# A change to a kernel

A Trainium2 kernel in raw Bass. Each change is traced through the code before it is run; then its result is given, and at the end why.

## The inputs

From the reference program:

~~~python
D_MODEL = 1024
BATCH = 1
SEQ = 512
DEPTH = 1
MIX_WIDTH = D_MODEL
HGRN_WIDTH = MIX_WIDTH // 2
HGRN_HEADS = 4
HGRN_HEAD_DIM = HGRN_WIDTH // HGRN_HEADS
CONV_WIDTH = MIX_WIDTH - HGRN_WIDTH
CONV_GROUPS = 8
CONV_K = 3
FFN_CONV_K = 3
D_FF = 2816
CHUNK = 64
EPS = 1e-6
IN_COLS = 4 * HGRN_WIDTH + 3 * CONV_WIDTH
DEPTH_2 = 2
N_A_LAYERS = DEPTH_2 // 2
N_B_LAYERS = DEPTH_2 - N_A_LAYERS
POOL_WINDOWS = (2, 4, 8, 16)
N_POOL_GROUPS = len(POOL_WINDOWS)
POOL_GROUP = D_MODEL // N_POOL_GROUPS
N_HEADS = 16
QK_NOPE_DIM = 128
QK_ROPE_DIM = 64
QK_DIM = QK_NOPE_DIM + QK_ROPE_DIM
V_DIM = 128
Q_LORA_RANK = 256
KV_LORA_RANK = 128
ROPE_THETA = 10000.0
Q_BLOCK = 128
RMS_EPS = 1e-6
_drawn_inputs = setup_inputs
def setup_inputs(seed=0):
    out = dict(first_inputs(seed))
    for name, value in second_inputs(seed + 1).items():
        if name != "x":
            out[name + "_2"] = value
    return out
def setup_inputs(seed=0):
    import zlib
    import numpy as np
    out = dict(_drawn_inputs(seed))
    spreads = {}
    factors = {'ffn_pre_norm_2': 8.0,
     'mix_norm_2': 6.092,
     'ffn_post_norm_2': 8.0,
     'pool_scale_2': 5.784,
     'kv_in_norm_2': 8.0,
     'ckv_norm_2': 22.654,
     'q_lora_norm_2': 8.0,
     'final_norm_2': 8.042}
    for name, (base, spread) in spreads.items():
        noise = np.random.default_rng([zlib.crc32(name.encode()), seed]).standard_normal(out[name].shape)
        drawn = base * np.exp(spread * noise) if base else spread * noise
        out[name] = __import__('jax').numpy.asarray(drawn.astype(out[name].dtype))
    for name, factor in factors.items():
        out[name] = (out[name] * factor).astype(out[name].dtype)
    return out
~~~

## The kernel

This version passes the check below. Parts that the changes do not touch are left out, as marked.

~~~python
from contextlib import ExitStack
import concourse.bass as bass
from concourse import mybir
F32 = mybir.dt.float32
F32R = mybir.dt.float32r
BF16 = mybir.dt.bfloat16
U8 = mybir.dt.uint8
ACT = mybir.ActivationFunctionType
ALU = mybir.AluOpType
AX_X = mybir.AxisListType.X
P = 128
T = 512
# ... lines 13 to 15 left out
FT = FF // P
TC = T // P
UC = 256
UNIT = DT * UC
# ... lines 20 to 23 left out
QR = 2
EPS = 1e-6
RING = 4
LOG_EXP = "natural_log_exp_and_others"
LEVELS = [1, 2, 4, 8, 16, 32, 64]
QUARTERS = 4
# ... lines 30 to 44 left out
UB, GB = {}, {}
_u = _g = 0
for _name, _nu, _ng in PHASES:
    UB[_name], GB[_name] = _u, _g
# ... lines 49 to 56 left out
CHUNKS = [2, 3, 3, 3]
# ... lines 58 to 60 left out
HT = T // 2
# ... lines 62 to 94 left out
def build(nc, A, out):
    ctx = ExitStack()
    with ctx:
        def sb(name, shape, dt=F32, where=ctx):
            return where.enter_context(nc.sbuf_tensor(name, shape, dt))
        def sem(name):
            return ctx.enter_context(nc.semaphore(name))
        xT = sb("xT", [P, DT * T])
        raw = sb("raw", [P, 2 * UNIT])
        whi = sb("whi", [P, 2 * UNIT], F32R)
        wlo = sb("wlo", [P, 2 * UNIT], F32R)
        R = sb("R", [P, T])
        acc = sb("acc", [P, T])
        sq = sb("sq", [P, 2 * T])
        work = sb("work", [P, 6 * T])
        Tt, At, Ut = (work[:, 2 * j * T:2 * (j + 1) * T] for j in range(3))
# ... lines 111 to 123 left out
        rowsum = sb("rowsum", [P, 8])
# ... lines 125 to 205 left out
        KN = sb("KN", [P, 4 * T], F32, at)
        QN = sb("QN", [P, 4 * T], F32, at)
        VV = sb("VV", [P, TC * 512], F32, at)
        QRt = sb("QRt", [P, 2 * T], F32, at)
        Prb = sb("Prb", [P, 10 * P], F32, at)
        rope_q = sb("rope_q", [P, 2 * T], F32, at)
        ckhi = sb("ckhi", [P, T], F32R, at)
        cklo = sb("cklo", [P, T], F32R, at)
        cqhi = sb("cqhi", [P, QR * T], F32R, at)
        cqlo = sb("cqlo", [P, QR * T], F32R, at)
# ... lines 216 to 223 stand in the diff
        ring, stat, misc = banks[:RING], banks[4], banks[5]
        bank_x, bank_y, bank_d = ([banks[b] for b in pair] for pair in ((0, 3), (1, 5), (2, 6)))
        plain_banks = [[banks[0:2], banks[2:4]], [banks[5:7], [banks[7], banks[4]]]]
        first_down, later_down = (0, 1, 2, 3, 4, 5, 6, 7), (0, 1, 2, 7, 4, 3, 5, 6)
        U_BANKS = (0, 1, 2, 7), (3, 5, 6, 0)
        Z_BANKS = 4, 7, 5, 6
# ... lines 230 to 246 left out
        qrope_turned = sem("qrope_turned")
# ... lines 248 to 252 left out
        groups_done = sem("groups_done")
        evacuated = sem("evacuated")
# ... lines 255 to 275 left out
        small_root = sem("small_root")
# ... lines 277 to 309 left out
        mixed_ready = sem("mixed_ready")
        inv_loaded = sem("inv_loaded")
        small_step = sem("small_step")
# ... lines 313 to 323 stand in the diff
        exp_ready = sem("exp_ready")
        recip_ready = sem("recip_ready")
        probs_ready = sem("probs_ready")
# ... lines 327 to 331 left out
        outlo_ready = sem("outlo_ready")
# ... lines 333 to 363 left out
        def tile(t, k, n=T):
            return t[:, k * n:(k + 1) * n] if isinstance(k, int) else t[:, bass.ds(k * n, n)]
# ... lines 366 to 368 left out
        def slot(t, n, kt=DT, width=UC):
# ... lines 370 to 402 left out
        def _(sp):
# ... lines 404 to 420 left out
            for j, part in enumerate([1, 0, 5, 6, 4, 3, 2]):
# ... lines 422 to 425 left out
                if j == 0:
                    for name, n in VECTORS:
                        if COL[name]:
                            sp.dma_start(rows[COL[name]:COL[name] + n, 0:P], vector_rows(name)).then_inc(rows_loaded, 16)
                    taps = A["ffn_conv_w"].rearrange("a b (k p) -> (a b k) p", p=P)
                    sp.dma_start(rows[0:88, P:2 * P], taps[0:88]).then_inc(rows_loaded, 16)
                    sp.dma_start(rows[0:44, 2 * P:3 * P], taps[88:132]).then_inc(rows_loaded, 16)
                    for dst, name in ((wide_masks, "masks"), (wide_causal, "causal"), (perm, "perm")):
                        sp.dma_start(dst[:, :], A[name]).then_inc(consts_loaded, 16)
            def column_blocks(name, w, ksplit, unroll=False):
                nk = len(ksplit)
                for i in steps(sp, 2, unroll):
                    for b in range(2):
                        k0 = 0
                        for j, kt in enumerate(ksplit):
                            s = (b * nk + j) % 2
                            c0 = i * (2 * UC) + b * UC
                            src = w[:, k0:k0 + kt, c0:c0 + UC] if isinstance(c0, int) else \
# ... lines 444 to 456 left out
            def ffn(m, between=None):
# ... lines 458 to 460 left out
                for c, pairs in enumerate(CHUNKS):
                    kt = 2 * pairs
# ... lines 463 to 476 left out
            sp.wait_ge(m7_done, strassen_no(1, FT // 2 - 1, 1) + 1)
            sp.dma_start(inv[:, :], A["inv_count"].to_broadcast([P, 4 * 16])).then_inc(inv_loaded, 16)
# ... lines 479 to 484 left out
            def load_rope_kv():
                sp.wait_ge(down_done, group_no(3, 0, 0))
                sp.dma_start(rope_kv[:, :], A["rope"]).then_inc(rope_kv_loaded, 16)
# ... lines 488 to 494 left out
            r0, r1 = raw[:, 0:UNIT], raw[:, UNIT:UNIT + 512]
            def quarter_weights(q):
                def cols_of(t):
                    return t[:, q * 512:(q + 1) * 512] if isinstance(q, int) else t[:, bass.ds(q * 512, 512)]
                def heads(t, e0, e1):
                    return uq[:, t, q * 4:(q + 1) * 4, e0:e1] if isinstance(q, int) else \
                        uq[:, t, bass.ds(q * 4, 4), e0:e1]
                sp.wait_ge(wlo_ready[0], split_count(q * 2 + UB["attn"], 0) - 4)
                if not isinstance(q, int):
                    sp.wait_ge(keys_split, 1)
                sp.dma_start(r0[:, 0:512], cols_of(uk)).then_inc(part_loaded, 16)
                sp.dma_start(r0[:, 512:1024], cols_of(uv)).then_inc(part_loaded, 16)
                sp.dma_start(r0[:, 1024:1536].rearrange("p (h e) -> p h e", h=4),
                             heads(0, 0, NOPE)).then_inc(part_loaded, 16)
                sp.dma_start(r0[:, 1536:2048].rearrange("p (h e) -> p h e", h=4),
                             heads(1, 0, NOPE)).then_inc(raw_ready[0], 16)
                sp.wait_ge(wlo_ready[1], split_count(q * 2 + (UB["attn"] + 1), 1) - 4)
                sp.dma_start(r1[:, 0:256].rearrange("p (h e) -> p h e", h=4),
# ... lines 513 to 524 stand in the diff
            sp.dma_start(g_row[:, :], A["final_norm_2"].rearrange("(o d) -> o d", o=1).to_broadcast([P, D])
                         ).then_inc(g_row_loaded, 16)
            for c in range(TC):
                if c in (0, 2, 3):
                    sp.wait_ge(scaled_vec, (1, 0, 2, 3)[c])
                if c in (1, 3):
                    sp.wait_ge(scaled_act, (0, 1, 0, 2)[c])
                sp.dma_start(out[0, c * P:(c + 1) * P, :], ob[:, c * D:(c + 1) * D]).then_inc(stored, 16)
            sp.wait_ge(stored, 16 * TC)
        @block.gpsimd
        def _(pool):
            nc.gpsimd.memset(ones[:, :], 1.0).then_inc(ones_ready, 1)
            nc.gpsimd.memset(eps[:, :], EPS).then_inc(ones_ready, 1)
            def rope_lo(n):
                pool.wait_ge(whi_ready[1], split_count(n, 1))
                c = slice(UNIT, UNIT + 512)
                nc.gpsimd.tensor_tensor(wlo[:, c], raw[:, c], whi[:, c].bitcast(F32), ALU.subtract
                                        ).then_inc(wlo_ready[1], 4)
            def split_lo(n, s):
                pool.wait_ge(whi_ready[s], split_count(n, s))
                c = slice(s * UNIT, (s + 1) * UNIT)
                nc.gpsimd.tensor_tensor(wlo[:, c], raw[:, c], whi[:, c].bitcast(F32), ALU.subtract
                                        ).then_inc(wlo_ready[s], 4)
            def sum_squares(name, splits=()):
# ... lines 549 to 551 left out
                for k in range(1, ADDS[name] + 1):
# ... lines 553 to 558 left out
                    nc.gpsimd.tensor_tensor(acc[:, :], a0, tile(sq, k % 2), ALU.add).then_inc(acc_added, 1)
            def unit_sums(m, i, h):
# ... lines 561 to 567 left out
                nc.gpsimd.tensor_tensor(a21, a11, a21, ALU.subtract).then_inc(adds_done[h], 1)
                pool.wait_ge(adds_done[h], base + 1)
                nc.gpsimd.tensor_tensor(s2, s1, a11, ALU.subtract).then_inc(adds_done[h], 1)
                pool.wait_ge(adds_done[h], base + 3)
                nc.gpsimd.tensor_tensor(s4, a12, s2, ALU.subtract).then_inc(adds_done[h], 1)
            def ffn_sums(m):
                for pos in range(4):
                    n = 4 * (m - 1) + pos
                    t, last = t_sums[pos % 2], t_last[:, pos * HT:(pos + 1) * HT]
# ... lines 577 to 581 left out
                    nc.gpsimd.tensor_tensor(t.rearrange("p (o c) -> p o c", o=3)[:, 0::2, :], parts[:, 1::2, :],
                                            parts[:, 0:2, :], ALU.subtract).then_inc(tsum_added, 1)
                    pool.wait_ge(tsum_added, 3 * n + 1)
                    nc.gpsimd.tensor_tensor(t[:, HT:2 * HT], w[3], t[:, 0:HT], ALU.subtract).then_inc(tsum_added, 1)
                    pool.wait_ge(tsum_added, 3 * n + 2)
                    nc.gpsimd.tensor_tensor(last, w[2], t[:, HT:2 * HT], ALU.subtract).then_inc(tsum_added, 1)
# ... lines 588 to 597 left out
            for l, hs in enumerate(LEVELS):
# ... lines 599 to 603 left out
                nc.gpsimd.tensor_tensor(e[:, :, 0, :], ref, b[:, :, 0, :], ALU.subtract).then_inc(level_arg, 1)
                nc.gpsimd.tensor_tensor(e[:, :, 1, :], b[:, :, 1, :], ref, ALU.subtract).then_inc(level_arg, 1)
# ... lines 606 to 637 left out
        def _(a):
# ... lines 639 to 704 left out
            def root(name, dst=None, sums=None):
                j = NORM[name]
                dst, sums = R[:, :] if dst is None else dst, stat[:, :] if sums is None else sums
# ... lines 708 to 776 left out
            def project(name, ksplit, norm, unroll=False, t=xT, limit=UNITS, after=None, seam=False):
                nk = len(ksplit)
                nc.scalar.preload_act_table_set(LOG_EXP)
                for i in steps(a, 2, unroll):
                    for b in range(2):
# ... lines 782 to 793 left out
                        for f in range(2):
# ... lines 795 to 801 left out
                            if seam:
                                a.wait_ge(groups_done, k + (GB[name] + 1))
                                src = ring[gr][:, :]
                            else:
                                a.wait_ge(evacuated, k + (GB[name] + 1))
                                src = tile(t, k)
# ... lines 808 to 831 left out
            def up(m, norm=None, conv=False):
                name = f"up{m}"
                gb, hb = GB[name], FT * m
# ... lines 835 to 883 left out
            def fill_down(m, c, b):
# ... lines 885 to 890 left out
                dst = sxhi[b // 2][:, 0:w] if s else whi[:, (b // 2) * UNIT:(b // 2) * UNIT + w]
# ... lines 892 to 902 left out
            def keep(m, i, h, which):
                u = strassen_no(m, i, h)
                done, kept_, src, at_ = {
# ... lines 906 to 1026 left out
            for u in range(2):
                for c in (0, 2):
                    a.wait_ge(u_done, 4 * u + c + 1)
                    nc.scalar.activation(mixed_u[:, c * D + u * T:c * D + (u + 1) * T], banks[U_BANKS[u][c]][:, :],
                                         ACT.Copy, scale=rcol[:, c:c + 1]).then_inc(u_act, 1)
# ... lines 1032 to 1052 left out
            def keys_hi(n, q, c0, c1, more):
                a.wait_ge(raw_ready[0], (n - 0) * 8 + 16)
                a.wait_ge(part_loaded, q * 48 + 48)
                nc.scalar.activation(whi[:, c0:c1], raw[:, c0:c1], ACT.Copy).then_inc(whi_ready[0], more)
            def rope_hi(n, q, value):
                a.wait_ge(raw_ready[1], (n - 1) * 8 + 16)
                a.wait_ge(rope_part_loaded, q * 16 + 16)
                a.wait_ge(groups_done, value)
                c = slice(UNIT, UNIT + 512)
                nc.scalar.activation(whi[:, c], raw[:, c], ACT.Copy).then_inc(whi_ready[1], 4)
            def query_hi(j):
# ... lines 1064 to 1088 stand in the diff
                def exps(h, i0=0, i1=TC):
                    for i in range(i0, i1):
                        e = 4 * h + i
                        a.wait_ge(negmax_ready, q * 16 + (e + 1))
                        c = 4 * (h % 2) + i
                        off = i * (i + 1) // 2 * P
                        nc.scalar.activation(probs(h)[:, off:off + (i + 1) * P], ring[i][:, 0:(i + 1) * P],
                                             ACT.Exp, bias=negmax[:, c:c + 1], scale=float((NOPE + ROPE) ** -0.5),
                                             accum_out=rowsum[:, c:c + 1]).then_inc(exp_ready, 1)
                exps(0)
                for h in range(4):
                    if h < 3:
                        exps(h + 1, 0, TC - 1 if h < 2 else TC)
                    if h < 3:
                        a.wait_ge(turned_ready, q * 12 + (3 * h + 2))
                        nc.scalar.activation(PT[:, 4 * P:7 * P], banks[5][:, 0:3 * P], ACT.Copy
                                             ).then_inc(turned_act, 1)
                    else:
                        a.wait_ge(turned_ready, q * 12 + (3 * h + 1))
                        nc.scalar.activation(PT[:, 0:4 * P], banks[4][:, 0:4 * P], ACT.Copy).then_inc(turned_act, 1)
                    a.wait_ge(turned_ready, q * 12 + (3 * h + 3))
                    nc.scalar.activation(PT[:, 7 * P:10 * P], banks[6][:, 0:3 * P], ACT.Copy).then_inc(turned_act, 1)
# ... lines 1111 to 1113 left out
                    nc.scalar.activation(tile(oThi, q * 4 + h), banks[7][:, :], ACT.Copy).then_inc(outhi_ready, 1)
# ... lines 1115 to 1135 left out
            a.wait_ge(small_root, smalls[0])
            a.wait_ge(rows_taken, DT)
            for c, d in ((1, slice(D, 2 * D)), (3, slice(3 * D + D // 2, 4 * D))):
                nc.scalar.activation(ob[:, d], ob[:, d], ACT.Copy, scale=rcol[:, c:c + 1]).then_inc(scaled_act, 1)
        @block.tensor
        def _(pe):
            def unit_ready(n, s):
                pe.wait_ge(wlo_ready[s], split_count(n, s))
# ... lines 1144 to 1147 left out
            def three(bank, whi_, wlo_, xhi, xlo, first, last):
                nc.tensor.matmul(bank, wlo_, xhi, start=first, stop=False)
                nc.tensor.matmul(bank, whi_, xlo, start=False, stop=False)
                return nc.tensor.matmul(bank, whi_, xhi, start=False, stop=last)
# ... lines 1152 to 1203 left out
            def up_unit(n, s, g, xg, order=range(DT)):
                unit_ready(n, s)
                w, wl = slot(whi, s), slot(wlo, s)
                for f in range(2):
                    bank_free(g + f)
                    bank = ring[(2 * s + f) % RING][:, :]
# ... lines 1210 to 1378 left out
            def old_ffn(m, norm):
# ... lines 1380 to 1382 left out
                for f in range(2):
                    pe.wait_ge(wlo_ready[0], split_count(n, 0) - 2 + 2 * f)
                    bank_free(GB[name] + 4 + f)
                    for k in range(DT):
                        last = three(ring[f][:, :], slot(whi, 0)[:, k, f * P:(f + 1) * P],
# ... lines 1388 to 1494 left out
            def turn_rows(k):
                bank = banks[turn_banks[k]]
# ... lines 1497 to 1503 left out
            def last_down(group):
                kt = 2 * CHUNKS[3]
# ... lines 1506 to 1525 left out
            def down_chunk(m, c):
                kt = 2 * CHUNKS[c]
                last = PAIR0[c] + CHUNKS[c] - 1
                def group(g, ks):
                    b, f = g // 2, g % 2
                    n, s = down_no(m, c, b), b % 2
                    if ks[0] == 0:
                        pe.wait_ge(wlo_ready[s], split_count(n, s))
                        pe.wait_ge(out_taken, 2 * unit_no(m, last, int(g > 4)) + 2 if c else
                                   2 * unit_no(m, int(g > 3), int(g in (2, 3, 4, 7))) + 2)
                        if group_no(m, c, g) >= 8:
                            pe.wait_ge(down_taken, group_no(m, c, g) - 7)
                    o = (b // 2) * UNIT
                    for k in ks:
                        pe.wait_ge(pair_ready, pair_no(m, PAIR0[c] + k // 2) + 1)
                        at_ = slice(k * UC + f * P, k * UC + (f + 1) * P)
                        if s:
                            left, left_lo = sxhi[b // 2][:, at_], sxlo[b // 2][:, at_]
                        else:
                            left, left_lo = whi[:, o + at_.start:o + at_.stop], wlo[:, o + at_.start:o + at_.stop]
                        ins = three(banks[(later_down if c else first_down)[g]][:, :], left, left_lo, tile(chi, k), tile(clo, k),
                                    k == 0, k == kt - 1)
                    if ks[-1] == kt - 1:
                        ins.then_inc(down_done, 1)
# ... lines 1550 to 1573 left out
            for w in range(4):
# ... lines 1575 to 1579 left out
                for c in range(TC):
# ... lines 1581 to 1584 left out
                    bank = banks[U_BANKS[u][c]][:, half * UC:(half + 1) * UC]
# ... lines 1586 to 1601 left out
            for k in range(DT):
                w, bank = k // 2, banks[Z_BANKS[k % 4]]
# ... lines 1604 to 1621 left out
            def narrow(name, norm, counts, bank0):
                for u in range(2):
                    unit_ready(UB[name] + u, u)
                    bank_free(GB[name] + u)
                    w, wl = slot(whi, u, DT, P), slot(wlo, u, DT, P)
                    for k in range(DT):
                        pe.wait_ge(xg_ready, XG[name] + k + 1)
                        m = three(ring[bank0 + u][:, :], w[:, k, :], wl[:, k, :], tile(xghi_kv if name == "kv" else xghi, k),
# ... lines 1630 to 1635 left out
            def key_extras():
# ... lines 1637 to 1639 left out
                nc.tensor.matmul(banks[7][:, :], perm[:, :], Ut[:, T:2 * T], start=True, stop=True
                                 ).then_inc(key_turned, 1)
            ffn(3, one_by_one, key_extras, (3, 0, 1))
            narrow("dq", "mix1", (1, 3), 0)
# ... lines 1644 to 1664 stand in the diff
                    if n == 7:
                        pe.wait_ge(small_log, 7)
                        pe.wait_ge(outlo_ready, q * 4 + 1)
                    if n > 7:
                        pe.wait_ge(evacuated, q * 14 + (gb + n - 7))
                    return banks[n % 8][:, :]
                def queries(x, n):
                    bank = group(n)
                    for kt in range(QR):
                        o = 1024 + kt * 512 + x * P
# ... lines 1675 to 1689 stand in the diff
                    three(group(6 + x), ckhi[:, c], cklo[:, c], w0[0][:, 512:1024], w0[1][:, 512:1024],
                          True, True).then_inc(groups_done, 1)
                for x in range(4):
# ... lines 1693 to 1699 stand in the diff
                        if h == 0:
                            if i == 3:
                                pe.wait_ge(evacuated, q * 14 + (gb + 12))
                        else:
                            pe.wait_ge(exp_ready, q * 16 + (4 * (h - 1) + i + 1))
# ... lines 1705 to 1724 stand in the diff
                        scores(h + 1, 0, TC - 1 if h < 2 else TC)
                    if h == 0:
                        pe.wait_ge(evacuated, q * 14 + (gb + 14))
                    for i in range(TC):
                        pe.wait_ge(probs_ready, q * 16 + (4 * h + i + 1))
                        off = i * (i + 1) // 2
                        for j in range(i + 1):
                            bank, at_ = [(banks[4], i), (banks[5], i - 1), (banks[6], i - 2), (banks[6], 2)][j]
                            m = nc.tensor.transpose(bank[:, at_ * P:(at_ + 1) * P],
# ... lines 1734 to 1740 left out
                    pe.wait_ge(outlo_ready, q * 4 + (h + 1))
                    seg = 0
                    for j in range(TC):
                        if j == (1 if h == 3 else 0):
                            pe.wait_ge(turned_vec, q * 4 + (h + 1))
                        elif j < 3:
                            pe.wait_ge(turned_act, q * 8 + (2 * h + (2 if j == 2 else 1)))
                        n = (TC - j) * P
                        m = nc.tensor.matmul(banks[7][:, j * P:T], VV[:, j * 512 + h * P:j * 512 + (h + 1) * P],
# ... lines 1750 to 1755 stand in the diff
            project("w_o", [8, 8], oThi, oTlo, outlo_ready, 1)
            ffn(4, one_by_one, lambda: sum_norm("post1"))
            pe.wait_ge(square_ready, DT * (NORM["final"] + 1))
            for c in range(TC):
                ins = nc.tensor.matmul(banks[2][:, c:c + 1], sq[:, T + c * P:T + (c + 1) * P], ones[:, 0:1],
# ... lines 1761 to 1763 left out
        def _(v):
            def split_lo(n, s):
                v.wait_ge(whi_ready[s], split_count(n, s))
                c = slice(s * UNIT, (s + 1) * UNIT)
                nc.vector.tensor_tensor(wlo[:, c], raw[:, c], whi[:, c].bitcast(F32), ALU.subtract
                                        ).then_inc(wlo_ready[s], 4)
            def xg_lo(xg, pos, k, t, gain, w=None):
# ... lines 1771 to 1773 left out
                if gain is None:
                    ins = nc.vector.tensor_tensor(tile(lo, k), t, hi, ALU.subtract)
# ... lines 1776 to 1823 left out
            def take(l, g):
                v.wait_ge(evacuated, g)
                for h in range(HH):
                    v.wait_ge(groups_done, g + 1)
                    nc.vector.copy_predicated(
                        SD[:, h * TC * P:(h + 1) * TC * P].rearrange("p (c t) -> p c t", c=TC),
                        mask[:, l:l + 1, :].to_broadcast([P, TC, P]),
                        ring[g % RING][:, :].rearrange("p (c t) -> p c t", c=TC)).then_inc(evacuated, 1)
                    g += 1
                return g
# ... lines 1834 to 2027 left out
            def up(m, norm=None, conv=False):
                name = f"up{m}"
                gb, hb = GB[name], FT * m
# ... lines 2031 to 2113 left out
            def take_unit(m, i, h):
                u = strassen_no(m, i, h)
                t = (Tt, At)[h]
                taken = 2 * unit_no(m, i, h)
# ... lines 2118 to 2265 left out
            for w in range(4):
                s0, b0 = span(w + 1), w * SPAN
                v.wait_ge(span_added, 3 + w)
                nc.vector.scalar_tensor_tensor(bands[:, b0 + 16:b0 + 16 + P], s0[:, 16:16 + P], 0.5 ** (w + 1),
                                               ident[:, :], ALU.mult, ALU.subtract).then_inc(band_ready, 1)
# ... lines 2271 to 2307 left out
            ck, krope = Ut[:, 0:T], Ut[:, T:2 * T]
            k0, k1 = kvt[:, 0:T], kvt[:, T:2 * T]
            v.wait_ge(groups_done, g + 2)
            nc.vector.tensor_tensor(ck, ring[2][:, :], R[:, :], ALU.mult).then_inc(evacuated, 2)
            v.wait_ge(evacuated, g + 2)
            v.wait_ge(groups_done, g + 4)
            nc.vector.tensor_tensor(krope, ring[3][:, :], R[:, :], ALU.mult).then_inc(evacuated, 2)
# ... lines 2315 to 2320 left out
            nc.vector.tensor_tensor(k0, banks[7][:, :], rope_kv[:, T:2 * T], ALU.mult).then_inc(ck_ready, 1)
            nc.vector.tensor_tensor(krope, krope, rope_kv[:, 0:T], ALU.mult).then_inc(ck_ready, 1)
            v.wait_ge(ck_ready, 2)
            nc.vector.tensor_tensor(krope, krope, k0, ALU.add).then_inc(ck_ready, 1)
            v.wait_ge(small_root, 6)
# ... lines 2326 to 2336 stand in the diff
                    nc.vector.tensor_tensor(cklo[:, :], Ut[:, 0:T], ckhi[:, :].bitcast(F32), ALU.subtract
                                            ).then_inc(latent_split, 1)
                else:
                    nc.vector.scalar_tensor_tensor(tile(cqlo, j - 1), tile(At, j - 1), col("q_lora_norm_2", j - 1),
                                                   tile(cqhi, j - 1).bitcast(F32), ALU.mult, ALU.subtract
                                                   ).then_inc(latent_split, 1)
            rstd("mix1")
            g = GB["dq"]
            for u in range(2):
                v.wait_ge(groups_done, g + (1, 4)[u])
                nc.vector.tensor_tensor(tile(At, u), ring[u][:, :], R[:, :], ALU.mult).then_inc(evacuated, (1, 3)[u])
                v.wait_ge(evacuated, g + (1, 4)[u])
                nc.vector.tensor_tensor(tile(PT, u), tile(At, u), tile(At, u), ALU.mult).then_inc(small_step, 1)
                if u == 0:
                    latent_lo(0)
# ... lines 2352 to 2357 stand in the diff
                v.wait_ge(whi_ready[s], split_count(n, s))
                nc.vector.tensor_tensor(wlo[:, c], raw[:, c], whi[:, c].bitcast(F32), ALU.subtract
                                        ).then_inc(wlo_ready[s], 4)
            scale = float((NOPE + ROPE) ** -0.5)
            v.wait_ge(rope_q_loaded, 16)
            gb = GB["attn"]
# ... lines 2364 to 2374 stand in the diff
                    v.wait_ge(groups_done, q * 14 + (gb + n + 1))
                    nc.vector.tensor_tensor(dst, banks[n % 8][:, :], R[:, :], ALU.mult).then_inc(evacuated, 1)
# ... lines 2377 to 2395 stand in the diff
                    nc.vector.tensor_tensor(tile(QRs, j), tile(QRs, j), rope_q[:, T:2 * T], ALU.mult
                                            ).then_inc(qrope_part, 1)
                for j in range(2):
                    v.wait_ge(qrope_part, q * 4 + (j + 3))
# ... lines 2400 to 2406 stand in the diff
                        v.wait_ge(scores_ready, q * 16 + (e + 1))
                        nc.vector.tensor_reduce(rowmax[:, c:c + 1], ring[i][:, 0:(i + 1) * P], AX_X, ALU.max
                                                ).then_inc(max_part, 1)
# ... lines 2410 to 2412 left out
                def normalise(h):
                    c0 = 4 * (h % 2)
                    v.wait_ge(exp_ready, q * 16 + (4 * h + 4))
                    nc.vector.reciprocal(rowinv[:, c0:c0 + 4], rowsum[:, c0:c0 + 4]).then_inc(recip_ready, 1)
# ... lines 2417 to 2424 left out
                for h in range(4):
# ... lines 2426 to 2431 left out
                        v.wait_ge(turned_ready, q * 12 + (3 * h + 2))
                        nc.vector.tensor_copy(PT[:, 4 * P:7 * P], banks[5][:, 0:3 * P]).then_inc(turned_vec, 1)
                    if h < 2:
# ... lines 2435 to 2443 stand in the diff
                    nc.vector.tensor_tensor(tile(oTlo, q * 4 + h), banks[7][:, :],
                                            tile(oThi, q * 4 + h).bitcast(F32), ALU.subtract
                                            ).then_inc(outlo_ready, 1)
                    if last and h == 1:
# ... lines 2448 to 2453 stand in the diff
            def after_block(b):
                for pos in ((0,), (1,), (), (2, 3))[b]:
                    plain_vec(4, pos)
            project("w_o", [8, 8], xT, 1.0, unroll=True, after=after_block)
            def last_tail(m):
                def take_rows(k):
                    f = slice(k * P, (k + 1) * P)
# ... lines 2461 to 2480 left out
            v.wait_ge(small_root, 8)
# ... lines 2482 to 2529 left out
~~~

## The check

Each version is built for the chip and then run in the instruction-level simulator with its race detector on. The run must end, and the outputs must be finite and agree with the reference within bounds. A version can fail by a data race, a semaphore race, a deadlock, NaN or inf, wrong values, a read of memory that it has not written, or a refusal by the build. The simulator fills memory that was never written with NaN and refuses most reads of bytes that still belong to an earlier tile.

## Change 1, to the kernel above

~~~diff
--- before.py
+++ after.py
@@ -216,8 +216,11 @@
         PT = sb("PT", [P, 10 * P], F32, at)
         at.close()
         kept = [kept0[:, :], sq[:, :]]
-        QRr = Prb[:, 0:2 * T]
-        QRs = work[:, 2 * T:4 * T]
+        QRr, QRs = sq[:, :], work[:, 4 * T:6 * T]
+        rope_lo_part = [Tt[:, j * T:(j + 1) * T] for j in range(2)]
+        halves_at = UNIT + 512
+        rope_two = [t[:, halves_at + e * T:halves_at + (e + 1) * T] for t in (whi, wlo) for e in range(2)]
+        rope_key = [t[:, halves_at + 2 * T:halves_at + 3 * T] for t in (whi, wlo)]
         def probs(h):
             return work[:, 2 * T:2 * T + 10 * P] if h % 2 == 0 else Prb[:, :]
         banks = [ctx.enter_context(nc.psum_tensor(f"bank{b}", [P, 512], F32)) for b in range(8)]
@@ -313,11 +316,15 @@
         ck_ready = sem("ck_ready")
         rope_kv_loaded = sem("rope_kv_loaded")
         rope_q_loaded = sem("rope_q_loaded")
-        latent_ready = sem("latent_ready")
         latent_hi = sem("latent_hi")
         latent_split = sem("latent_split")
         qrope_part = sem("qrope_part")
         qrope_ready = sem("qrope_ready")
+        rope_hi_done = sem("rope_hi_done")
+        rope_lo_done = sem("rope_lo_done")
+        rope_moved = [sem("rope_moved0"), sem("rope_moved1")]
+        rope_key_hi = sem("rope_key_hi")
+        rope_key_ready = sem("rope_key_ready")
         scores_ready = sem("scores_ready")
         max_part = sem("max_part")
         negmax_ready = sem("negmax_ready")
@@ -513,12 +520,30 @@
                              heads(0, NOPE, NOPE + ROPE)).then_inc(rope_part_loaded, 16)
                 sp.dma_start(r1[:, 256:512].rearrange("p (h e) -> p h e", h=4),
                              heads(1, NOPE, NOPE + ROPE)).then_inc(raw_ready[1], 16)
+            def turn_queries(q, taken):
+                sp.wait_ge(evacuated, taken)
+                for b in range(4):
+                    src, dst = slice(b * 32, b * 32 + 32), slice((b ^ 1) * 32, (b ^ 1) * 32 + 32)
+                    sp.dma_start(QRs[dst, :], QRr[src, :]).then_inc(qrope_turned, 16)
+            def join_halves(q):
+                for j in range(2):
+                    sp.wait_ge(rope_lo_done, q * 2 + (j + 1))
+                    sp.dma_start(rope_two[2 * j][64:128, :].bitcast(F32), rope_lo_part[j][0:64, :]
+                                 ).then_inc(rope_moved[j], 16)
+                    sp.dma_start(rope_two[2 * j + 1][0:64, :].bitcast(F32), rope_lo_part[j][64:128, :]
+                                 ).then_inc(rope_moved[j], 16)
             quarter_weights(0)
             sp.wait_ge(down_done, group_no(4, 0, 0))
             sp.dma_start(rope_q[:, :], A["rope"]).then_inc(rope_q_loaded, 16)
-            with sp.Fori(1, QUARTERS) as q:
+            quarter_weights(1)
+            turn_queries(0, GB["attn"] + 6)
+            join_halves(0)
+            with sp.Fori(2, QUARTERS) as q:
                 quarter_weights(q)
-            sp.wait_ge(qrope_turned, QUARTERS * 64)
+                turn_queries(q - 1, q * 14 + (GB["attn"] - 12))
+                join_halves(q - 1)
+            turn_queries(QUARTERS - 1, (QUARTERS - 1) * 14 + GB["attn"] + 2)
+            join_halves(QUARTERS - 1)
             column_blocks("w_o", kp(A["w_o_2"][0]), [8, 8])
             ffn(4)
             sp.wait_ge(m7_done, strassen_no(4, FT // 2 - 1, 1) + 1)
@@ -1064,25 +1089,25 @@
                 a.wait_ge(evacuated, GB["dq"] + (1, 4)[j])
                 nc.scalar.activation(tile(cqhi, j), tile(At, j), ACT.Copy, scale=col("q_lora_norm_2", j)
                                      ).then_inc(latent_hi, 1)
-            def turn_queries(q):
-                a.wait_ge(evacuated, q * 14 + (GB["attn"] + 6))
-                for b in range(4):
-                    src, dst = slice(b * 32, b * 32 + 32), slice((b ^ 1) * 32, (b ^ 1) * 32 + 32)
-                    nc.scalar.dma_start(QRs[dst, :], QRr[src, :]).then_inc(qrope_turned, 16)
+            def rope_queries_hi(q):
+                for j in range(2):
+                    a.wait_ge(qrope_ready, q * 2 + (j + 1))
+                    nc.scalar.activation(rope_two[2 * j], tile(QRt, j), ACT.Copy).then_inc(rope_hi_done, 1)
+                    nc.scalar.activation(rope_two[2 * j + 1][64:128, :], QRt[64:128, j * T:(j + 1) * T], ACT.Copy
+                                         ).then_inc(rope_hi_done, 1)
             a.wait_ge(groups_done, GB["dq"] + 1)
             keys_hi(UB["attn"], 0, 0, 1024, 2)
-            a.wait_ge(latent_ready, 1)
+            a.wait_ge(ck_ready, 4)
             nc.scalar.activation(ckhi[:, :], Ut[:, 0:T], ACT.Copy).then_inc(latent_hi, 1)
+            nc.scalar.activation(rope_key[0], Ut[:, T:2 * T], ACT.Copy).then_inc(rope_key_hi, 1)
             keys_hi(UB["attn"], 0, 1024, UNIT, 2)
             query_hi(0)
             rope_hi(UB["attn"] + 1, 0, GB["dq"] + 4)
             query_hi(1)
             root_of(R[:, :], banks[7][:, :], QR * P, query_sums, 1)
             def attend(q):
-                if isinstance(q, int):
-                    turn_queries(q)
-                else:
-                    turn_queries(q)
+                rope_queries_hi(q)
+                if not isinstance(q, int):
                     rope_hi(q * 2 + (UB["attn"] + 3), q + 1, q * 14 + (GB["attn"] + 6))
                     a.wait_ge(groups_done, q * 14 + (GB["attn"] + 14))
                     keys_hi(q * 2 + (UB["attn"] + 2), q + 1, 0, UNIT, 4)
@@ -1644,21 +1669,32 @@
             w0 = whi[:, 0:UNIT], wlo[:, 0:UNIT]
             w1 = whi[:, UNIT:2 * UNIT], wlo[:, UNIT:2 * UNIT]
             gb = GB["attn"]
-            def keys(x):
+            def keys(x, bank):
                 c = slice(x * P, (x + 1) * P)
-                three(banks[x][:, :], w0[0][:, c], w0[1][:, c], ckhi[:, :], cklo[:, :], True, True
+                three(banks[bank][:, :], w0[0][:, c], w0[1][:, c], ckhi[:, :], cklo[:, :], True, True
                       ).then_inc(groups_done, 1)
             pe.wait_ge(keys_split, 1)
             pe.wait_ge(latent_split, 1)
             for x in range(4):
                 if x == 1:
                     pe.wait_ge(evacuated, GB["dq"] + 4)
-                keys(x)
+                keys(x, x)
             pe.wait_ge(small_step, 3)
             nc.tensor.matmul(banks[7][:, :], ones[:, :], PT[:, 0:T], start=True, stop=False)
             nc.tensor.matmul(banks[7][:, :], ones[:, :], PT[:, T:2 * T], start=False, stop=True
                              ).then_inc(query_sums, 1)
             pe.wait_ge(rstd_log, NORM["mix1"] + 1)
+            def rope_queries(bank):
+                for j in range(2):
+                    for kt in range(QR):
+                        o = kt * 256 + j * P
+                        m = three(banks[bank + j][:, :], w1[0][:, o:o + P], w1[1][:, o:o + P],
+                                  tile(cqhi, kt), tile(cqlo, kt), kt == 0, kt == QR - 1)
+                    m.then_inc(groups_done, 1)
+            unit_ready(UB["attn"] + 1, 1)
+            pe.wait_ge(latent_split, 1 + QR)
+            rope_queries(4)
+            pe.wait_ge(rope_key_ready, 1)
             def attend(q):
                 last = isinstance(q, int)
                 def group(n):
@@ -1675,15 +1711,6 @@
                         m = three(bank, w0[0][:, o:o + P], w0[1][:, o:o + P],
                                   tile(cqhi, kt), tile(cqlo, kt), kt == 0, kt == QR - 1)
                     m.then_inc(groups_done, 1)
-                unit_ready(q * 2 + (UB["attn"] + 1), 1)
-                pe.wait_ge(latent_split, 1 + QR)
-                for j in range(2):
-                    bank = group(4 + j)
-                    for kt in range(QR):
-                        o = kt * 256 + j * P
-                        m = three(bank, w1[0][:, o:o + P], w1[1][:, o:o + P],
-                                  tile(cqhi, kt), tile(cqlo, kt), kt == 0, kt == QR - 1)
-                    m.then_inc(groups_done, 1)
                 unit_ready(q * 2 + UB["attn"], 0)
                 for x in range(4):
                     c = slice(x * P, (x + 1) * P)
@@ -1693,7 +1720,7 @@
                     queries(x, 10 + x)
                 def scores(h, i0=0, i1=TC):
                     if h % 2 == 0:
-                        pe.wait_ge(qrope_ready, q * 2 + (h // 2 + 1))
+                        pe.wait_ge(rope_moved[h // 2], q * 32 + 32)
                     for i in range(i0, i1):
                         if i == i0:
                             pe.wait_ge(evacuated, q * 14 + (gb + 11 + h))
@@ -1705,20 +1732,23 @@
                         n = (i + 1) * P
                         nc.tensor.matmul(ring[i][:, 0:n], QN[:, h * T + i * P:h * T + (i + 1) * P],
                                          KN[:, h * T:h * T + n], start=True, stop=False)
-                        r = (h // 2) * T + i * P
-                        nc.tensor.matmul(ring[i][:, 0:n], QRt[:, r:r + P], Tt[:, (h % 2) * T:(h % 2) * T + n],
-                                         start=False, stop=False)
+                        for key in rope_key:
+                            nc.tensor.matmul(ring[i][:, 0:n], rope_two[h][:, i * P:(i + 1) * P], key[:, 0:n],
+                                             start=False, stop=False)
                         nc.tensor.matmul(ring[i][:, i * P:n], identb[:, :], causal[:, :],
                                          start=False, stop=True).then_inc(scores_ready, 1)
                 def next_keys(h):
                     if last:
                         return
+                    for x in (0, 1) if h == 2 else (2, 3):
+                        pe.wait_ge(exp_ready, q * 16 + (4 * 3 + x + 1))
                     if h == 2:
+                        unit_ready(q * 2 + (UB["attn"] + 3), 1)
+                        rope_queries(0)
+                    else:
                         unit_ready(q * 2 + (UB["attn"] + 2), 0)
-                    for x in (0, 1) if h == 2 else (2, 3):
-                        if h == 2:
-                            pe.wait_ge(exp_ready, q * 16 + (4 * 3 + x + 1))
-                        keys(x)
+                        for x in range(2):
+                            keys(x, 2 + x)
                 scores(0)
                 for h in range(4):
                     if h < 3:
@@ -1750,6 +1780,9 @@
                                              PT[:, seg:seg + n], start=(j == 0), stop=(j == TC - 1))
                         seg += n
                     m.then_inc(out_ready, 1)
+                if not last:
+                    for x in range(2, 4):
+                        keys(x, 2 + x)
             with pe.Fori(0, QUARTERS - 1) as q:
                 attend(q)
             attend(QUARTERS - 1)
@@ -2326,11 +2359,8 @@
             nc.vector.scalar_tensor_tensor(ck, ck, col("ckv_norm_2", 0), k1, ALU.mult, ALU.mult).then_inc(ck_ready, 1)
             ffn(3, None, plain_tail("dq", "mix_norm_2", 8))
             v.wait_ge(groups_done, GB["dq"])
-            nc.vector.memset(Tt[64:128, 0:T], 0.0)
-            nc.vector.memset(Tt[0:64, T:2 * T], 0.0).then_inc(outlo_ready, 1)
+            nc.vector.memset(rowsum[:, :], 0.0).then_inc(outlo_ready, 1)
             v.wait_ge(ck_ready, 4)
-            nc.vector.tensor_copy(Tt[0:64, 0:T], Ut[0:64, T:2 * T])
-            nc.vector.tensor_copy(Tt[64:128, T:2 * T], Ut[64:128, T:2 * T]).then_inc(latent_ready, 1)
             def latent_lo(j):
                 v.wait_ge(latent_hi, j + 1)
                 if j == 0:
@@ -2352,6 +2382,9 @@
                     v.wait_ge(whi_ready[0], split_count(UB["attn"], 0) - 2)
                     nc.vector.tensor_tensor(wlo[:, 0:1024], raw[:, 0:1024], whi[:, 0:1024].bitcast(F32), ALU.subtract
                                             ).then_inc(keys_split, 1)
+            v.wait_ge(rope_key_hi, 1)
+            nc.vector.tensor_tensor(rope_key[1], Ut[:, T:2 * T], rope_key[0].bitcast(F32), ALU.subtract
+                                    ).then_inc(rope_key_ready, 1)
             latent_lo(1)
             latent_lo(2)
             for s, n, c in ((0, UB["attn"], slice(1024, UNIT)), (1, UB["attn"] + 1, slice(UNIT, UNIT + 512))):
@@ -2364,11 +2397,27 @@
             for b in (0, 2):
                 minus = rope_q[b * 32:b * 32 + 32, T:2 * T]
                 nc.vector.tensor_scalar(minus, minus, -1.0, None, ALU.mult).then_inc(sin_signed, 1)
-            def take_keys(q, x):
-                v.wait_ge(groups_done, q * 14 + (gb + x + 1))
-                nc.vector.tensor_copy(tile(KN, x), banks[x][:, :]).then_inc(evacuated, 1)
+            def take_keys(q, x, n):
+                v.wait_ge(groups_done, q * 14 + (gb + n + 1))
+                nc.vector.tensor_copy(tile(KN, x), banks[n][:, :]).then_inc(evacuated, 1)
+            def take_rope(q, n):
+                for j in range(2):
+                    v.wait_ge(groups_done, q * 14 + (gb + n + j + 1))
+                    nc.vector.tensor_tensor(tile(QRr, j), banks[n + j][:, :], R[:, :], ALU.mult).then_inc(evacuated, 1)
+            def rope_cosines(q, n):
+                for j in range(2):
+                    v.wait_ge(evacuated, q * 14 + (gb + n + j + 1))
+                    nc.vector.tensor_tensor(tile(QRt, j), tile(QRr, j), rope_q[:, 0:T], ALU.mult
+                                            ).then_inc(qrope_part, 1)
+            def rope_queries_lo(q, j):
+                v.wait_ge(rope_hi_done, q * 4 + (2 * j + 2))
+                nc.vector.tensor_tensor(rope_lo_part[j].bitcast(F32R), tile(QRt, j), rope_two[2 * j].bitcast(F32),
+                                        ALU.subtract).then_inc(rope_lo_done, 1)
             for x in range(4):
-                take_keys(0, x)
+                take_keys(0, x, x)
+            v.wait_ge(small_root, 7)
+            take_rope(0, 4)
+            rope_cosines(0, 4)
             def attend(q):
                 last = isinstance(q, int)
                 def take(n, dst):
@@ -2377,19 +2426,6 @@
                 def take_values(n):
                     v.wait_ge(groups_done, q * 14 + (gb + n + 1))
                     nc.vector.tensor_copy(tile(VV, n - 6), banks[n % 8][:, :]).then_inc(evacuated, 1)
-                v.wait_ge(small_root, 7)
-                for j in range(2):
-                    take(4 + j, tile(QRr, j))
-                take_values(6)
-                take_values(7)
-                for j in range(2):
-                    v.wait_ge(evacuated, q * 14 + (gb + 5 + j))
-                    nc.vector.tensor_tensor(tile(QRt, j), tile(QRr, j), rope_q[:, 0:T], ALU.mult
-                                            ).then_inc(qrope_part, 1)
-                take_values(8)
-                take_values(9)
-                for j in range(2):
-                    take(10 + j, tile(QN, j))
                 v.wait_ge(qrope_turned, q * 64 + 64)
                 v.wait_ge(sin_signed, 2)
                 for j in range(2):
@@ -2400,7 +2436,11 @@
                     nc.vector.tensor_tensor(tile(QRt, j), tile(QRt, j), tile(QRs, j), ALU.add
                                             ).then_inc(qrope_ready, 1)
                 for j in range(2):
-                    take(12 + j, tile(QN, 2 + j))
+                    take_values(6 + 2 * j)
+                    take_values(7 + 2 * j)
+                    rope_queries_lo(q, j)
+                for j in range(4):
+                    take(10 + j, tile(QN, j))
                 def maxes(h, i0=0, i1=TC):
                     for i in range(i0, i1):
                         e, c = 4 * h + i, 4 * (h % 2) + i
@@ -2435,9 +2475,12 @@
                         maxes(h + 1, TC - 1)
                     if h < 3:
                         normalise(h + 1)
-                    if h > 1 and not last:
-                        for x in (0, 1) if h == 2 else (2, 3):
-                            take_keys(q + 1, x)
+                    if h == 2 and not last:
+                        take_rope(q + 1, 0)
+                    elif h == 3 and not last:
+                        take_keys(q + 1, 0, 2)
+                        take_keys(q + 1, 1, 3)
+                        rope_cosines(q + 1, 0)
                     if last and h == 2:
                         half_lo(UB["w_o"], 0, 1)
                     v.wait_ge(outhi_ready, q * 4 + (h + 1))
@@ -2448,6 +2491,9 @@
                         half_lo(UB["w_o"], 0, 0)
                     elif last and h == 3:
                         split_lo(UB["w_o"] + 1, 1)
+                if not last:
+                    take_keys(q + 1, 2, 4)
+                    take_keys(q + 1, 3, 5)
             with v.Fori(0, QUARTERS - 1) as q:
                 attend(q)
             attend(QUARTERS - 1)
~~~

### Trace

1. Diff in order.
 - Buffers: `QRr` becomes `sq`, `QRs` becomes `work[:, 4T:6T]`. New views are `rope_lo_part` (in `Tt`), `rope_two` and `rope_key` (upper part of slot 1 of `whi`/`wlo`).
 - Semaphores: `latent_ready` goes; `rope_hi_done`, `rope_lo_done`, `rope_moved[2]`, `rope_key_hi`, `rope_key_ready` come.
 - SP: gains `turn_queries` and `join_halves`; the final `qrope_turned` wait goes.
 - ACT: `rope_queries_hi`, `rope_key[0]`, wait on `ck_ready` 4.
 - PE: rope groups move to the prologue (banks 4, 5) and to h == 2 (banks 0, 1). Next keys use banks 2, 3, then 4, 5. Two rope matmuls per score.
 - Vector: memset of `rowsum`, `rope_key[1]`, `take_rope`, `rope_cosines`, `rope_queries_lo`, reordered evacuation.

2. Extents. `UNIT = DT * UC` = 2048 and `halves_at` = 2560. `rope_two` covers 2560:3584 and `rope_key` 3584:4096, exactly the end of `[P, 2 * UNIT]`. The rope weights use 2048:2560, and `rope_hi`/`rope_lo` write only that slice, so later quarters' weights miss the new views. Nothing is allocated, so no space question arises.

3. Arithmetic. `rope_two[0..3]` is whi e0, whi e1, wlo e0, wlo e1, indexed by head. For pair j, `rope_two[2j]` first holds the rounded value on all 128 partitions. After the subtraction its partitions 64:128 receive the lo part of head 2j. `rope_two[2j+1]` has hi in 64:128 and receives the lo part from `rope_lo_part[j][64:128]` in 0:64. The old code filled both halves of `Tt` from the matching half of `Ut[:, T:2T]`, one per head, so that buffer carries the key twice. Each head gets (hi + lo)·key_hi + (hi + lo)·key_lo, the full product.

4. Is the low part read before the DMA overwrites the hi part? `rope_queries_lo` waits `q*4 + 2j+2`: 2 and 4 at q = 0, 14 and 16 at q = 3, after both ACT writes of that pair. SP waits `q*2 + (j+1)` on `rope_lo_done`, then issues two DMAs of 16. PE waits `q*32 + 32` on `rope_moved[h // 2]`. The Trainium skill says only the full count of a DMA semaphore means landed data; 32 is both DMAs complete, and the next pair cannot start before the next `rope_lo_done`. The chain covers ACT, vector and both transfers.

5. Types. The DMA destination is `.bitcast(F32)` and its source is F32, so no cast is asked of the SP queue. The vector writes the source through `bitcast(F32R)`, so the moved bits are already rounded. Partition moves use dim 0 only. ACT and vector operands start on partition 0 or 64. Each added matmul has F32R on both sides.

6. Group numbers. The prologue issues keys 0..3 on banks 0..3 and rope on 4, 5. Quarter 0 then has values at 6..9 and queries at 10..13. Quarter 1 onward starts with rope as groups 0, 1, keys 0, 1 as groups 2, 3 on banks 2, 3, and keys 2, 3 as groups 4, 5 on banks 4, 5. `take_rope(q+1, 0)` waits +1, +2; `take_keys(q+1, 0, 2)` and `(1, 3)` wait +3, +4; `(2, 4)` and `(3, 5)` wait +5, +6. Sum 14. SP waits `gb+6` for q = 0; loop trip q = 2 waits 28 + gb − 12 = gb+16 = 14+gb+2; the last is 42+gb+2. All match the second rope evacuation.

7. Bank reuse. `group(8)` wants +1 (bank 0), `group(10)` +3 (bank 2), `group(12)` +5 (bank 4): each names the group that held the bank under the new numbering. Before rope on banks 0, 1 PE waits `exp_ready` for h = 3, i = 0, 1; before keys on 2, 3 it waits i = 2, 3. The maxima precede those exps through `negmax_ready`. The end-of-quarter keys on banks 4, 5 follow PV at h = 3, which waited `turned_act` 2h+1, 2h+2 and `turned_vec` h+1, so all three copies are done. Bank 6 is free by the same waits, and bank 7 by `outlo_ready q*4+1`. No bank is shared at once.

8. Does `QRs` (2048:3072) clash with `probs(2)` (1024:2304)? They overlap at 2048:2304. The next quarter's turn DMA waits for `take_rope` evacuations, which need `rope_queries(0)`. That needs h = 3 exps, and the helper follows h = 2's transposes unless lines 1734 to 1740 are arranged oddly; the printed transposes come before that gap and no call stands earlier. PE completes in order, so `probs(2)` has been read. In the next quarter `exps(0)` rewrites 1024:2304 only after scores, which need `rope_moved`, itself after the `QRs` adds. Closed.

9. First-use overlap with `Ut`. `turn_queries(0)` overwrites ck and krope after gb+6. Readers are `ckhi`, `rope_key[0]`, `cklo` and `rope_key[1]`; the vector's reads wait on ACT's and stand before `take_rope(0, 4)`. Closed. `QRr` in `sq`: the next `take_rope` comes after the vector's `qrope_turned` wait, so the DMA reads are over.

10. Progress of SP. `quarter_weights(1)` needs quarter 0's splits, made by the vector in its prologue. Trip q = 2 needs quarter 1's `wlo_ready`, which follows `groups_done gb+14` inside attend(0); attend(0) already had turn and join 0. Trip q = 3 likewise needs attend(1), served in trip 2. The vector's `rope_queries_lo` waits on ACT, whose first work in attend is `rope_queries_hi`. No cycle.

11. `QRt`, `Tt`, `KN` rewrites. `rope_cosines(q+1)` runs at h = 3, after ACT's reads (`rope_hi_done`). `Tt` is rewritten after scores that waited the moves. KN 0, 1 and later 2, 3 are rewritten after all scores. `qrope_part` stays 4 per quarter: 2 cosines, 2 sines. `rowsum` memset keeps the one `outlo_ready` increment and precedes every exp.

12. Slot 1's other users. `rope_key[0]` is written after `groups_done dq+1`, past FFN 3's matmuls; dq's matmuls read only DT·P = 1024 columns, 2048:3072. The width of dq's second lo split is in left-out lines. At the end, `split_lo(UB["w_o"] + 1, 1)` at h = 3 clears `wlo` after `maxes(3)`, so scores are done. The ACT hi split for that unit is left out; it would matter if placed before head 3's scores. Neither unseen line can carry a fault verdict.

13. Weighing: counts, banks and buffers close. The riskiest new access is the turn DMA into `QRs` over `probs(2)`, closed by `take_rope` waiting for rope groups queued behind the transposes. Remaining doubt is the hidden slot 1 splits. The forecast is a pass.

Verdict before the run: it passes the check (chance of passing: 77 in 100).

### Result

The version failed with a data race.

~~~text
RaceCondition: Single-core race (core 0)
WRITE(whi) without proper synchronization with prior op READ(whi) which is DVE instruction #1112, but this WRITE is only synchronized with DVE instructions through #1111.
Prior Instruction I-20736 : DVE TensorTensor out=[dt.float32r@wlo_set+2048:[[4096, 128], [1, 2048]]] in=[dt.float32@raw_set+2048:[[4096, 128], [1, 2048]], dt.float32@whi_set+2048:[[4096, 128], [1, 2048]]] op=AluOpType.subtract  update:S[wlo_ready1]+=4
Current Instruction I-3471 : ACT Activation out=[dt.float32r@whi_set+3584:[[4096, 128], [1, 512]]] in=[dt.float32@work_set+2560:[[3072, 128], [1, 512]], 0, 1, 0] func=ActivationFunctionType.Copy  update:S[rope_key_hi]++1
~~~

## Trying a fix

The message has ACT writing `rope_key[0]`, `whi` from 3584, 512 wide, unordered against DVE #1112. That DVE subtraction reads `whi` from 2048, 2048 wide, and adds 4 to `wlo_ready1`; it is likely the lo split of `dq`'s second unit. Before the new activation ACT waits for `groups_done` at `dq` + 1, which needs only unit 0's split, and `ck_ready` 4, raised before `ffn(3, ...)`. Neither covers slot 1. The repair can supply the count that `narrow` awaits through `unit_ready`; placed before the copy, it also orders `rope_key[1]` through `rope_key_hi`. Another guard was lost: `quarter_weights(1)` now gets an int and skips `keys_split`, which it awaited inside the loop before overwriting `raw[:, 0:1024]`. That wait is restored too.

~~~diff
--- before.py
+++ after.py
@@ -508,5 +508,5 @@
                         uq[:, t, bass.ds(q * 4, 4), e0:e1]
                 sp.wait_ge(wlo_ready[0], split_count(q * 2 + UB["attn"], 0) - 4)
-                if not isinstance(q, int):
+                if not isinstance(q, int) or q > 0:
                     sp.wait_ge(keys_split, 1)
                 sp.dma_start(r0[:, 0:512], cols_of(uk)).then_inc(part_loaded, 16)
@@ -1100,4 +1100,5 @@
             a.wait_ge(ck_ready, 4)
             nc.scalar.activation(ckhi[:, :], Ut[:, 0:T], ACT.Copy).then_inc(latent_hi, 1)
+            a.wait_ge(wlo_ready[1], split_count(UB["dq"] + 1, 1))
             nc.scalar.activation(rope_key[0], Ut[:, T:2 * T], ACT.Copy).then_inc(rope_key_hi, 1)
             keys_hi(UB["attn"], 0, 1024, UNIT, 2)
~~~

ACT's copy now follows the slot 1 split at the count PE already uses. The next increment of `wlo_ready[1]` needs `rope_hi`, later on ACT, so the wait is not overtaken. The split ran before the copy in the failing run, so no cycle is expected. `keys_split` is raised in the vector's prologue without help from SP's second load. The main risk is a second fault in the left-out `w_o` splits of slot 1, against head 3's scores. Chance of passing: 77 in 100.

The patched version passed the check.

The run confirms that the patch cures the race; it was not run on a chip. The copy gives up any overlap with the slot 1 split. The `keys_split` hunk was not tested alone. It likely adds no needed order: the `wlo_ready[0]` wait before it already counts a DVE split that stands after the `keys_split` one. Naming the read as the second `dq` unit's split was a marked guess at left-out lines.

## Why change 1 failed

The rule comes from the message: a compute write on one engine needs a wait chain from another engine's earlier read of the same bytes. Before the change ACT wrote nothing in slot 1 between that split and `rope_hi`, whose wait for `GB["dq"] + 4` implies it. By the code, a chip would likely keep its results: dq's second matmuls read only 2048:3072, and DVE later rewrites `wlo` 3584:4096 with `rope_key[1]`, so the racing bytes are discarded.

The trace in hindsight. Step 12 went wrong. It let `rope_key[0]` pass because it is "written after `groups_done dq+1`, past FFN 3's matmuls" and because dq's matmuls read only 2048:3072. That tested PE as reader and left out the split on DVE. It also did not ask which dq unit's split `dq+1` proves.

The printed `narrow` calls `unit_ready(UB[name] + u, u)` separately for each u, so the first group does not prove the split of dq's second unit in slot 1. The printed vector `split_lo` slices `s * UNIT` to `(s + 1) * UNIT`, which includes 3584:4096 whatever columns the matmuls use. The step named the width of that split as open, yet did not ask whether any wait ordered it at all. Its last sentence, "Neither unseen line can carry a fault verdict", was false, since the message names a slot 1 split as the racing read. Step 13 then took the buffers as closed and forecast a pass.

Step 9 checked the same copy only as a reader of `Ut`, not as a writer of `whi`. Step 2 showed that later quarters' weights miss the new views, but did not ask about the last full-width unit before them. Step 10 did not note that `quarter_weights(1)`, now called with an int, skips its `keys_split` wait; no run showed a fault there.

To carry over. When a new view takes the unused tail of a shared weight slot, check the first write against every earlier access to those bytes on any engine, a full-width hi/lo split included. Find which slot's semaphore the wait relied on really implies.
